# A change to a kernel

A Trainium2 kernel in raw Bass. Each change is traced through the code before it is run; then its result is given, and at the end why.

## The inputs

From the reference program:

~~~python
D_MODEL = 1024
BATCH = 1
SEQ = 1024
DEPTH = 2
DEC_BATCH = 1
DEC_SEQ = 32
PAST_LEN = 512
CHUNK = 64
Q_BLOCK = 128
N_PAIRS = DEPTH // 2
HEAD_DIM = 64
H_A = 4
DH_A = 64
A_W = H_A * 2 * DH_A
H_B = 8
B_LEFT = 8
REL_CLIP = 128
B_W = H_B * HEAD_DIM
H_C = 8
KV_C = 2
C_WINDOW = 128
C_LEFT = C_WINDOW // CHUNK
C_W = H_C * HEAD_DIM
C_KV = KV_C * HEAD_DIM
H_D = 8
D_W = H_D * HEAD_DIM
H_IDX = 4
D_IDX = 64
TOPK_MAX = 256
NUM_BUCKETS = 32
MAX_DISTANCE = 128
H_T5 = H_A + H_C + H_D
D_FF = -(-(8 * D_MODEL) // (3 * 256)) * 256
N_IN_EVEN = 3 * A_W + 3 * B_W
N_IN_ODD = C_W + 2 * C_KV + D_W + 2 * HEAD_DIM + H_IDX * D_IDX + D_IDX + H_IDX
D_MIX_EVEN = A_W + B_W
D_MIX_ODD = C_W + D_W
ALPHA = (2 * DEPTH) ** 0.25
BETA = (8 * DEPTH) ** -0.25
LN_EPS = 1e-5
NEG = -1e30
kernel_name = 'hybrid_chunk_streaming_encoder_step'
_drawn_inputs = setup_inputs
def setup_inputs(seed: int = 0) -> dict:
    key = jax.random.key(seed)
    ks = jax.random.split(key, 20)
    f32 = jnp.float32
    def nrm(k, shape, scale):
        return jax.random.normal(k, shape, f32) * scale
    b_win = min(B_LEFT * CHUNK, PAST_LEN)
    c_win = min(C_WINDOW, PAST_LEN)
    return {
        'x_prompt': nrm(ks[0], (BATCH, SEQ, D_MODEL), 1.0),
        'x_sample': nrm(ks[1], (DEC_BATCH, DEC_SEQ, D_MODEL), 1.0),
        'cache_a_kv': nrm(ks[2], (N_PAIRS, DEC_BATCH, PAST_LEN, 2, H_A, 2 * DH_A), 1.0),
        'cache_b_kv': nrm(ks[3], (N_PAIRS, DEC_BATCH, b_win, 2, H_B, HEAD_DIM), 1.0),
        'cache_c_kv': nrm(ks[4], (N_PAIRS, DEC_BATCH, c_win, 2, KV_C, HEAD_DIM), 1.0),
        'cache_d_kv': nrm(ks[5], (N_PAIRS, DEC_BATCH, PAST_LEN, 2, HEAD_DIM), 1.0),
        'cache_d_kidx': nrm(ks[6], (N_PAIRS, DEC_BATCH, PAST_LEN, D_IDX), 1.0),
        't5_table': nrm(ks[7], (NUM_BUCKETS, H_T5), 0.3),
        'w_in_even': nrm(ks[8], (N_PAIRS, D_MODEL, N_IN_EVEN), D_MODEL ** -0.5),
        'w_out_even': nrm(ks[9], (N_PAIRS, D_MIX_EVEN, D_MODEL), BETA * D_MIX_EVEN ** -0.5),
        'lambda_a': nrm(ks[10], (N_PAIRS, 4, DH_A), 0.1),
        'subln_a': 1.0 + nrm(ks[11], (N_PAIRS, 2 * DH_A), 0.02),
        'relb_b': nrm(ks[12], (N_PAIRS, 2 * REL_CLIP + 1, H_B), 0.3),
        'w_in_odd': nrm(ks[13], (N_PAIRS, D_MODEL, N_IN_ODD), D_MODEL ** -0.5),
        'w_out_odd': nrm(ks[14], (N_PAIRS, D_MIX_ODD, D_MODEL), BETA * D_MIX_ODD ** -0.5),
        'sinks_c': nrm(ks[15], (N_PAIRS, H_C), 0.5),
        'ln_g': 1.0 + nrm(ks[16], (DEPTH, 2, D_MODEL), 0.02),
        'ln_b': nrm(ks[17], (DEPTH, 2, D_MODEL), 0.02),
        'w_ffn_in': nrm(ks[18], (DEPTH, D_MODEL, 2 * D_FF), D_MODEL ** -0.5),
        'w_ffn_out': nrm(ks[19], (DEPTH, D_FF, D_MODEL), BETA * D_FF ** -0.5),
    }
def setup_inputs(seed=0):
    import zlib
    import numpy as np
    out = dict(_drawn_inputs(seed))
    spreads = {}
    factors = {'cache_b_kv': 3.058, 'subln_a': 23.114, 'relb_b': 8.0, 'sinks_c': 55.235}
    for name, (base, spread) in spreads.items():
        noise = np.random.default_rng([zlib.crc32(name.encode()), seed]).standard_normal(out[name].shape)
        drawn = base * np.exp(spread * noise) if base else spread * noise
        out[name] = __import__('jax').numpy.asarray(drawn.astype(out[name].dtype))
    for name, factor in factors.items():
        out[name] = (out[name] * factor).astype(out[name].dtype)
    return out
~~~

## The kernel

This version passes the check below. Parts that the changes do not touch are left out, as marked.

~~~python
import math
from contextlib import ExitStack
import numpy as np
import concourse.bass as bass
from concourse import mybir
F32 = mybir.dt.float32
F32R = mybir.dt.float32r
BF16 = mybir.dt.bfloat16
I32 = mybir.dt.int32
ALU = mybir.AluOpType
ACT = mybir.ActivationFunctionType
P = 128
D_MODEL, SEQ, DEC, PAST, DEPTH = 1024, 1024, 32, 512, 2
T = SEQ + DEC
KB = D_MODEL // P
CH = T // 3
NT = SEQ // P
# ... lines 18 to 26 left out
N_BUCKETS, MAX_DIST = 32, 128
# ... lines 28 to 32 left out
MAPS = 2
CACHE = {"A": PAST // P, "B": PAST // P, "C": 1, "D": PAST // P}
WINDOW = {"A": NT, "B": 5, "C": 2, "D": NT}
def tile_spec(kind, t):
    if t == NT:
        nk = CACHE[kind] * P + DEC
        return DEC, SEQ, SEQ, nk, (WINDOW[kind] - CACHE[kind] - 1) * P, NT
    j0 = max(0, t + 1 - WINDOW[kind])
    nk = (t + 1 - j0) * P
    return P, t * P, j0 * P, nk, WINDOW[kind] * P - nk, j0
def key_blocks(nk):
    return [(j * P, min(P, nk - j * P)) for j in range(-(-nk // P))]
def block_groups(nk):
    blocks = list(enumerate(key_blocks(nk)))
    return [blocks[a:a + 4] for a in range(0, len(blocks), 4)]
B_MAPS = {"A": 1, "B": 2, "C": 2, "D": 2}
P_MAPS = {"A": 1, "B": 2, "C": 2, "D": 2}
TM_ALL = [range(0, 4), range(4, 8), range(8, 9)]
INDEX_TILES = range(2, NT + 1)
# ... lines 52 to 55 left out
    _at += tile_spec("D", _t)[3]
MASK_W = _at
# ... lines 58 to 66 left out
N_IDX = len(INDEX_TILES)
# ... lines 68 to 72 left out
EV_KINDS = "AAAABBBB"
EV_LAST = len(EV_KINDS) - 1
TILES = NT + 1
EV_STEPS = TILES * len(EV_KINDS)
EV_CHUNKS = [(0, 3 * P), (3 * P, 3 * P), (6 * P, T - 6 * P)]
EV_TILES = [[0, 1, 2], [3, 4, 5], [6, 7, NT]]
# ... lines 79 to 87 left out
def prob_blocks(n):
    kind = EV_KINDS[n // TILES]
    nk = tile_spec(kind, n % TILES)[3]
    blocks = [(m, j) for m in range(P_MAPS[kind]) for j in range(len(key_blocks(nk)))]
    return [blocks[a:a + 4] for a in range(0, len(blocks), 4)]
def side_groups(n):
    g, t = n // TILES, n % TILES
    groups = []
# ... lines 96 to 105 left out
def transpose_order():
    order = [(what, 0, c) for c in range(3) for what in "kv"] + [("cache", 0, 0)]
    for n in range(EV_STEPS + 1):
        groups = range(len(prob_blocks(n - 1))) if n else []
# ... lines 110 to 113 left out
EV_T = {key: n for n, key in enumerate(transpose_order())}
def e_pos(j):
    return EV_HEAD.index(j) if j < TILES else j
def head_rows(p):
    return [("kv"[EV_HEAD[p - 1] // 3], 0, EV_HEAD[p - 1] % 3)] if 1 <= p <= 6 else []
def high_copies(q, i):
    return 6 * q + (i if i < 3 else i - 3) + 1
# ... lines 121 to 126 stand in the diff
OD_P = {job: p for p, job in enumerate(OD_JOBS)}
OD_JOB_STEPS = {2: (6, 7, 8), 3: (10, 11, 12), 4: (15, 16, 17), 5: (19, 20, 21), 6: (24, 25, 26), 7: (28, 30, 32),
                8: (38, 39, 40), 9: (47, 48, 49), 10: (56, 57, 58)}
OD_JOB_AT = {n: OD_P[u, c] for u, steps in OD_JOB_STEPS.items() for c, n in enumerate(steps)}
OD_HIGH_AT = {(n + 2 * c if u >= 8 else n): OD_P[u, c] for u, steps in OD_JOB_STEPS.items() for c, n in enumerate(steps)}
OD_STAGED = [p for p, (u, c) in enumerate(OD_JOBS) if OD_UNITS[u][0] != "C"]
OD_SPLIT = [p for p in OD_STAGED if OD_UNITS[OD_JOBS[p][0]][0] != "K"]
OD_PART = dict(units=len(OD_UNITS) + KB, jobs=len(OD_JOBS) + 3 * KB)
# ... lines 135 to 156 stand in the diff
    for n in range(OD_STEPS + 1):
        groups = range(len(od_blocks(n - 1))) if n else []
        order += [("p", n - 1, k) for k in groups if k < 2]
        order += od_side(n)
        order += [("p", n - 1, k) for k in groups if k >= 2]
    return order + [("o", OD_LAST, k) for k in (1, 2)]
OD_T = {key: n for n, key in enumerate(od_transpose_order())}
# ... lines 164 to 183 left out
BITS = 32
# ... lines 185 to 188 left out
    nk = tile_spec("D", t)[3]
# ... lines 190 to 205 left out
def build(nc, io):
    ctx = ExitStack()
    with ctx:
        def sb(name, shape, dt=F32, stack=ctx):
            return stack.enter_context(nc.sbuf_tensor(name, shape, dt))
        def sem(name):
            return ctx.enter_context(nc.semaphore(name))
        Xh, Xl = sb("Xh", [P, KB, T], F32R), sb("Xl", [P, KB, T], F32R)
# ... lines 214 to 257 left out
            lam_j = sb("lam_j", [P, HD], stack=s)
        with ExitStack() as s:
# ... lines 260 to 266 stand in the diff
                dProb = sb("dProb", [P, 2, MAPS, SEQ], stack=d)
# ... lines 268 to 274 stand in the diff
                for a in range(2):
                    oKT[a] = sb(f"oKT{a}", [P, SEQ + P + DEC], stack=d)
                cBias1 = sb("cBias1", [P, MAPS * 2 * P], stack=d)
            sb("odd_pad", [P, 2 * NT * P + MAPS * SEQ + 2 * MAPS * SEQ], stack=s)
            run = sb("run", [P, SEQ], stack=s)
            with ExitStack() as d:
                QI = sb("QI", [P, 2, T], stack=d)
# ... lines 282 to 311 left out
        ps = ctx.enter_context(nc.psum_tensor("ps", [P, 8, 512], F32))
# ... lines 313 to 318 left out
        o_park = nc.dram_tensor("o_park", [len(EV_KINDS), 2, P, T], F32).ap()
# ... lines 320 to 332 left out
        S = {n: sem(n) for n in names}
# ... lines 334 to 380 left out
        def x_group(g):
            t, half = g // 2, g % 2
# ... lines 383 to 413 left out
        def e_output(g, k):
# ... lines 415 to 418 left out
            return Xh[:, g, cols], Xl[:, g, cols]
        def o_tbank(key):
            return ps[:, 4 + OD_T[key] % 2, :].rearrange("p (j c) -> p j c", j=4)
        def o_evicted(key):
            return S[f"o_tev{OD_T[key] % 2}"], OD_T[key] // 2 + 1
        def o_unit_slot(u):
            return (BASE["OD"]["units"] + u) % 2
# ... lines 426 to 434 stand in the diff
            width = WINDOW[OD_KINDS[g]] * P
# ... lines 436 to 442 stand in the diff
            return ps[:, 6, n % 4 * P:n % 4 * P + P]
        def o_job_bank(p):
            return ps[:, 0 if p == len(OD_HEAD) - 1 else 7, :]
        def o_staged(p):
            return oStage[:, OD_STAGED.index(p) % 2, :]
# ... lines 448 to 461 left out
        def _(sp):
# ... lines 463 to 472 left out
            def even_layer():
# ... lines 474 to 524 left out
                def park_output(g, k):
# ... lines 526 to 528 left out
                    for half, buf in enumerate(e_output(g, k)):
                        sp.dma_start(o_park[g, half, :, cols], buf.bitcast(F32)).then_inc(S["e_ost"], 16)
# ... lines 531 to 573 left out
                sp.wait_ge(S["d_done"], e_jobs(EV_STEPS))
                for g in range(EV_LAST - 1):
                    sp.wait_ge(S["e_res"], 3 + g)
                    for half, buf in enumerate((Xh, Xl)):
                        sp.dma_start(buf[:, g, :].bitcast(F32), o_park[g, half]).then_inc(S["e_old"], 16)
# ... lines 579 to 581 left out
            def odd_layer():
# ... lines 583 to 588 left out
                def load_cache_d():
                    sp.wait_ge(S["acc"], d0("acc", 4 * N_IDX))
                    sp.wait_ge(S["stores"], d0("stores", 32))
                    c = io["cache_d_kv"][0, 0].rearrange("(t p) a d -> p t (a d)", p=P)
                    for half in range(2):
                        ts = slice(2 * half, 2 * half + 2)
# ... lines 595 to 603 stand in the diff
                    kind = OD_KINDS[q]
                    width = WINDOW[kind] * P
# ... lines 606 to 624 left out
                def park_output(g, k):
# ... lines 626 to 628 left out
                    for half, buf in enumerate(o_output(g, k)):
                        sp.dma_start(o_park[g, half, :, cols], buf.bitcast(F32)).then_inc(S["o_ost"], 16)
# ... lines 631 to 658 left out
                park_output(2, 0)
                load_unit(od, 10)
# ... lines 661 to 678 stand in the diff
                with sp.Fori(0, GROUPS) as i:
                    at = At(f"F{l}", i)
# ... lines 681 to 697 left out
        def _(pool):
# ... lines 699 to 708 left out
            def split_unit(at, n):
# ... lines 710 to 718 left out
                if old >= 0:
                    pool.wait_ge(S["d_done"], at0("jobs", end[old]))
                elif not (isinstance(at.i, int) and at.i == 0):
                    pool.wait_ge(S["d_done"], at0("jobs", end[old + per["units"]] - per["jobs"]))
# ... lines 723 to 734 left out
            def slots_free(phase):
                pool.wait_ge(S["d_done"], At(phase)("jobs"))
            def even_layer():
# ... lines 738 to 776 left out
                def residual(k):
                    pool.tensor_tensor(Y[:, k, :], Xh[:, k, :].bitcast(F32), Xl[:, k, :].bitcast(F32), ALU.add).then_inc(S["e_res"], 1)
# ... lines 779 to 796 left out
            def odd_layer():
                ln, d0 = At("LN1"), At("D0")
                steps = [0]
                def split(u):
                    n, slot = BASE["OD"]["units"] + u, o_unit_slot(u)
                    pool.wait_ge(w_loaded[slot], n // 2 * 32)
                    if u < 2:
                        pool.wait_ge(S["d_done"], d0("jobs", 6 if u == 0 else 9))
                    else:
                        pool.wait_ge(S["d_done"], o_jobs({0: 6, 1: 5}.get(u - 2, 3 * (u - 1))))
# ... lines 807 to 835 left out
                def residual(k):
                    pool.tensor_tensor(Y[:, k, :], Xh[:, k, :].bitcast(F32), Xl[:, k, :].bitcast(F32), ALU.add).then_inc(S["o_res"], 1)
# ... lines 838 to 846 left out
                pool.wait_ge(S["acc"], d0("acc", 4 * N_IDX))
# ... lines 848 to 855 left out
                split(7)
                split(8)
# ... lines 858 to 867 stand in the diff
            def split_ffn(l):
                slots_free(f"F{l}")
# ... lines 870 to 884 left out
        def _(pe):
# ... lines 886 to 892 left out
            def product(at, unit, n, c, rows=P):
# ... lines 894 to 897 left out
                mm.then_inc(S["d_done"], 1)
# ... lines 899 to 915 left out
            def even_layer():
                ev = At("EV")
                def x_transposes(c):
                    pe.wait_ge(x_loaded[c], 16 * 3)
                    for g in range(6 * c, 6 * c + 6):
                        t, half = g // 2, g % 2
# ... lines 922 to 932 left out
                def job(j, part):
                    q, i = j // TILES, j % TILES
                    u = 3 * q + i // 3
                    if part.start == 0:
                        if i % 3 == 0:
                            ready(ev, u)
                        if q == 0 and i < 6:
                            pe.wait_ge(S["t_ev"], 6 * (i % 3 + 1))
                        p = e_pos(j)
                        old = p - 3 if p <= TILES else p - 1
                        if old >= 0:
                            pe.wait_ge(S["e_kt"], old + 1)
                    first, n = EV_CHUNKS[i % 3]
                    for k in part:
                        mm = three(e_job_bank(j)[:, 0:n], e_unit_slot(u), k, Xh[:, k, first:first + n], Xl[:, k, first:first + n],
                                   k == 0, k == KB - 1)
                    if part.stop == KB:
                        mm.then_inc(S["d_done"], 1)
                def score(n, m):
# ... lines 952 to 972 left out
                def prob_transposes(n, k):
                    if k == 0:
                        if EV_KINDS[n // TILES] == "A":
                            pe.wait_ge(S["e_probs"], n + 1)
                        else:
                            pe.wait_ge(S["e_exps"], MAPS * (n + 1))
                    bank_free(("p", n, k))
                    for b, (m, j) in enumerate(prob_blocks(n)[k]):
                        tr = pe.transpose(e_tbank(("p", n, k))[:, b, :], e_prob(n, m)[:, j * P:(j + 1) * P], ident[:, :])
                    tr.then_inc(S["e_t"], 1)
                def values(n, k):
# ... lines 984 to 997 left out
                    last = len(key_blocks(nk)) - 1
# ... lines 999 to 1028 left out
                def side(n):
                    for what, g, k in side_groups(n):
                        if what in "kv":
                            row_transposes(what, g, k)
                        elif what == "cache":
                            cache_transposes(g)
                        else:
                            output_transposes(g, k)
# ... lines 1037 to 1045 left out
                for n in range(EV_STEPS + 1):
                    groups = len(prob_blocks(n - 1)) if n else 0
# ... lines 1048 to 1098 left out
            def ffn(l):
                def up(at, n, c, first):
# ... lines 1101 to 1112 left out
                    mm.then_inc(S["d_done"], 1)
                def group(at, first):
# ... lines 1115 to 1125 left out
                    for j in range(3 * KB):
# ... lines 1127 to 1138 left out
                        mm.then_inc(S["d_done"], 1)
# ... lines 1140 to 1143 left out
            def odd_layer():
# ... lines 1145 to 1148 left out
                def job(p, part):
                    u, c = OD_JOBS[p]
                    if part.start == 0:
                        if c == 0:
                            ready(od, u)
                        if p:
                            pe.wait_ge(S["o_kt"], p)
                    first, n = EV_CHUNKS[c]
                    for k in part:
                        mm = three(o_job_bank(p)[:, 0:n], o_unit_slot(u), k, Xh[:, k, first:first + n], Xl[:, k, first:first + n],
                                   k == 0, k == KB - 1)
                    if part.stop == KB:
                        mm.then_inc(S["d_done"], 1)
                def index_scores(n):
                    t = INDEX_TILES[n]
                    nq, q0, k0, nk, _, _ = tile_spec("D", t)
                    for h in range(4):
# ... lines 1166 to 1169 left out
                        for a in range(0, nk, 512):
                            w = min(512, nk - a)
                            mm = pe.matmul(index_bank(e)[0:nq, a:a + w], QI[hs, h // 2, q0:q0 + nq],
# ... lines 1173 to 1179 stand in the diff
                    if n >= back:
                        pe.wait_ge(S["o_soft"], MAPS * (n - back) + m + 1)
                    if m == 0 and t % 3 == 0:
                        p = OD_P[OD_QUERIES[g], t // 3]
                        if kind == "C":
                            pe.wait_ge(S["o_kt"], p + 1)
                        else:
                            pe.wait_ge(S["o_lo"], OD_SPLIT.index(p) + 1)
                    if m == 0 and t == 0 and kind == "C" and g % 2 == 0:
                        pe.wait_ge(S["o_hi"], OD_STAGED.index(OD_P[3 * (g // 2), 2]) + 1)
                    if m == 0 and t == NT:
                        sem, k = o_evicted(("cache", g // 2 if kind == "C" else 2, 0))
# ... lines 1192 to 1198 left out
                    else:
                        masked = t in MASK_AT
                        if masked and m == 0:
                            pe.wait_ge(S["o_mask"], MASK_ORDER.index(t) + 1)
# ... lines 1203 to 1212 left out
                def prob_transposes(n, k):
                    if k == 0:
                        pe.wait_ge(S["o_exps"], MAPS * (n + 1))
                    bank_free(("p", n, k))
                    for b, (m, j) in enumerate(od_blocks(n)[k]):
# ... lines 1218 to 1224 stand in the diff
                        if n >= 4:
                            pe.wait_ge(S["o_onorm"], n - 3)
                        if t == 0:
                            for c in range(3):
                                sem, b = o_evicted(("kv", 3 * (g // 2) if kind == "C" else 5, c))
                                pe.wait_ge(sem, b)
                    sem, c = o_evicted(("p", n, k))
                    pe.wait_ge(sem, c)
                    last = len(key_blocks(nk)) - 1
                    for b, (m, j) in enumerate(od_blocks(n)[k]):
                        mm = pe.matmul(o_out(n)[:, HD * m:HD * m + HD], o_probT(n)[:, 4 * k + b, :], o_values(g)[:, v0 + j, HD:P],
                                       start=(j == 0), stop=(j == last))
# ... lines 1237 to 1246 left out
                def cache_transposes(i):
                    pe.wait_ge(S[f"o_cache{i}"], 32)
                    bank_free(("cache", i, 0))
                    rows = [oV[i][:, NT, 0:HD]] if i < 2 else [dV[:, NT + t, 0:HD] for t in range(PAST // P)]
                    for b, src in enumerate(rows):
# ... lines 1252 to 1258 stand in the diff
                    tr.then_inc(S["o_t"], 1)
                def side(n):
                    for what, g, k in od_side(n):
                        if what == "kv":
                            row_transposes(g, k)
                        elif what == "cache":
                            cache_transposes(g)
                        else:
                            output_transposes(g, k)
                for n in range(N_IDX):
                    index_scores(n)
                    if n < len(OD_HEAD):
                        job(n, range(KB))
                pe.wait_ge(S["relu"], d0("relu", 4 * N_IDX))
# ... lines 1273 to 1280 stand in the diff
                    if n in OD_JOB_AT:
                        job(OD_JOB_AT[n], range(0, KB // 2))
                    for k in range(min(2, groups)):
                        prob_transposes(n - 1, k)
                    if n in OD_JOB_AT:
                        job(OD_JOB_AT[n], range(KB // 2, KB))
# ... lines 1287 to 1292 stand in the diff
                    output_transposes(OD_LAST, k)
                pe.wait_ge(S["o_old"], 32 * OD_LAST)
                for k in range(3):
                    sem, n = o_evicted(("o", OD_LAST, k))
                    pe.wait_ge(sem, n)
                for o in range(3 * KB):
# ... lines 1299 to 1307 left out
                    mm.then_inc(S["d_done"], 1)
# ... lines 1309 to 1344 left out
        def _(act):
# ... lines 1346 to 1353 left out
            def rows_out(at, g, tiles, dst, first, cols=P):
                act.wait_ge(S["t_done"], at("tgroups", g + 1))
                rows = DEC if tiles[0] == NT else P
                act.activation(dst[0:rows, first:first + len(tiles), :], t_bank(at, g)[0:rows, 0:len(tiles), 0:cols], ACT.Copy).then_inc(S["t_ev"], 1)
            def count_below(part):
                act.wait_ge(S["trial"], part + 1)
                for t in ACT_TILES:
                    n = INDEX_TILES.index(t)
                    nq, _, _, nk, _, _ = tile_spec("D", t)
                    cols = slice(MASK_AT[t], MASK_AT[t] + nk)
                    act.activation(sel_mask[0:nq, cols], acc_s[0:nq, cols], ACT.Sign, bias=trial[0:nq, n:n + 1].bitcast(F32), scale=-1.0,
                                   accum_out=n_found[0:nq, n:n + 1]).then_inc(S["counted"], 1)
# ... lines 1366 to 1374 left out
            def even_layer():
# ... lines 1376 to 1397 left out
                def job_high(j):
                    q, i = j // TILES, j % TILES
                    c = i % 3
                    first, n = EV_CHUNKS[c]
                    src = e_staged(j)[:, 0:n]
                    if i // 3 == 1:
                        return
                    act.wait_ge(S["e_kt"], e_pos(j) + 1)
                    for m in range(MAPS):
                        if i < 3:
                            for a, w, col in e_key_columns(c):
                                ins = act.activation(eK[q % 2][own[0], m, col:col + w], src[own[m], a:a + w], ACT.Copy)
                        else:
                            for half in range(2):
                                ins = act.activation(eQH[own[half], m, first:first + n], src[own[m]], ACT.Copy)
                    ins.then_inc(S["e_hi"], 1)
                def token_rows(what, q, c):
                    act.wait_ge(S["e_t"], EV_T[what, q, c] + 1)
                    tiles = key_tiles(EV_KINDS[q], c) if what == "k" else EV_TILES[c]
                    stores, buf, new = ("e_kst", eKtm, NT) if what == "k" else ("e_vst", eV[q % 2], NT + PAST // P)
# ... lines 1418 to 1445 left out
                def side(n):
                    for what, g, k in side_groups(n):
                        if what in "kv":
                            token_rows(what, g, k)
                        elif what == "cache":
                            cache_keys(g)
                        else:
                            output_high(g, k)
                def prob_rows(n, k):
                    act.wait_ge(S["e_t"], EV_T["p", n, k] + 1)
                    b = len(prob_blocks(n)[k])
                    act.activation(eProbT[:, 4 * k:4 * k + b, :], e_tbank(("p", n, k))[:, 0:b, :], ACT.Copy)\
                        .then_inc(e_evicted(("p", n, k))[0], 1)
                def exps(n):
                    g, t = n // TILES, n % TILES
                    nq, nk = tile_spec(EV_KINDS[g], t)[0], tile_spec(EV_KINDS[g], t)[3]
                    act.wait_ge(S["e_soft"], MAPS * (n + 1))
                    for m in range(MAPS):
                        pr = e_prob(n, m)[0:nq, 0:nk]
                        act.activation(pr, pr, ACT.Exp, bias=eNm[0:nq, t, m:m + 1], scale=-1.0,
                                       accum_out=eSm[0:nq, t, m:m + 1]).then_inc(S["e_exps"], 1)
                def output_rows(n):
                    g, t = n // TILES, n % TILES
                    nq = DEC if t == NT else P
                    act.wait_ge(S["e_rcp"], n + 1)
                    act.wait_ge(S["e_pv"], n + 1)
                    if EV_KINDS[g] == "A":
                        rc = eRc[0:nq, t, 0:1]
                        act.activation(eO[0:nq, g % 2, t, :], e_out(n)[0:nq], ACT.Copy, scale=rc)
                        act.activation(eJunk[0:nq, :], e_out(n)[0:nq], ACT.Square, scale=rc,
                                       accum_out=eSsq[0:nq, g % 2, t:t + 1]).then_inc(S["e_onorm"], 1)
                        return
                    act.activation(eO[0:nq, g % 2, t, own[0]], e_out(n)[0:nq, own[0]], ACT.Copy, scale=eRc[0:nq, t, 0:1])
                    act.activation(eO[0:nq, g % 2, t, own[1]], e_out(n)[0:nq, own[1]], ACT.Copy,
                                   scale=eRc[0:nq, t, 1:2]).then_inc(S["e_onorm"], 1)
# ... lines 1481 to 1497 left out
                for n in range(EV_STEPS + 1):
                    groups = len(prob_blocks(n - 1)) if n else 0
# ... lines 1500 to 1568 left out
            def odd_layer():
# ... lines 1570 to 1573 left out
                    nq, _, _, nk, _, _ = tile_spec("D", t)
# ... lines 1575 to 1580 left out
                def job_copy(p):
# ... lines 1582 to 1590 left out
                    if at >= 2:
# ... lines 1592 to 1595 left out
                        if old in OD_SPLIT:
                            act.wait_ge(S["o_lo"], OD_SPLIT.index(old) + 1)
                    act.wait_ge(S["d_done"], o_jobs(p + 1))
                    act.activation(o_staged(p)[:, 0:n], src, ACT.Copy, scale=HD ** -0.5 if what == "D" else 1.0).then_inc(S["o_kt"], 1)
                def job_high(p):
                    u, c = OD_JOBS[p]
                    first, n = EV_CHUNKS[c]
                    what, a = OD_UNITS[u]
                    if what == "C":
                        return
                    src = o_staged(p)
                    act.wait_ge(S["o_kt"], p + 1)
                    if what == "D":
                        for m in range(MAPS):
                            ins = act.activation(dQH[own[m], m, first:first + n], src[own[m], 0:n], ACT.Copy)
                    else:
                        keys = oKT[a] if what == "K" else dKK
                        for half in range(2):
                            for at, w, col in o_key_columns(u, c):
                                ins = act.activation(keys[own[half], col:col + w], src[own[0], at:at + w], ACT.Copy)
                    ins.then_inc(S["o_hi"], 1)
                def token_rows(u, c):
                    act.wait_ge(S["o_t"], OD_T["kv", u, c] + 1)
                    what, a = OD_UNITS[u]
                    buf, new = (oV[a], NT + 1) if what == "K" else (dV, NT + PAST // P)
# ... lines 1621 to 1634 left out
                def output_high(g, k):
                    act.wait_ge(S["o_t"], OD_T["o", g, k] + 1)
                    if g == OD_LAST:
                        act.wait_ge(S["o_res"], 1)
                    elif 3 * g + k >= 1:
                        act.wait_ge(S["o_ost"], 32 * (3 * g + k))
# ... lines 1641 to 1643 left out
                def side(n):
                    for what, g, k in od_side(n):
                        if what == "kv":
                            token_rows(g, k)
                        elif what == "cache":
                            cache_keys(g)
                        else:
                            output_high(g, k)
                def prob_rows(n, k):
                    act.wait_ge(S["o_t"], OD_T["p", n, k] + 1)
                    b = len(od_blocks(n)[k])
# ... lines 1655 to 1665 stand in the diff
                    if kind == "C":
                        for m in range(MAPS):
                            h = MAPS * g + m
# ... lines 1669 to 1679 stand in the diff
                    act.activation(oO[0:nq, t, own[0]], o_out(n)[0:nq, own[0]], ACT.Copy, scale=oRc[0:nq, t, 0:1])
                    act.activation(oO[0:nq, t, own[1]], o_out(n)[0:nq, own[1]], ACT.Copy,
                                   scale=oRc[0:nq, t, 1:2]).then_inc(S["o_onorm"], 1)
                for n in range(N_IDX):
                    index_relu(n)
                    if n < len(OD_HEAD) - 1:
                        job_copy(n)
                        job_high(n)
                act.wait_ge(S["acc"], d0("acc", 4 * N_IDX))
                act.wait_ge(S["stores"], d0("stores", 32))
                token_rows(0, 0)
                token_rows(0, 1)
                job_copy(len(OD_HEAD) - 1)
# ... lines 1693 to 1701 stand in the diff
                    if n < OD_STEPS:
# ... lines 1703 to 1719 stand in the diff
            act.wait_ge(S["vec_ld"], 16 * 4)
            layer_norm("LN0", 0)
# ... lines 1722 to 1724 left out
            new = SEQ + PAST
            act.wait_ge(S["ln_lo"], At("LN1")("ln_lo", 3))
            for n, (unit, c) in enumerate(D0_JOBS):
                act.wait_ge(S["d_done"], at("jobs", n + 1))
# ... lines 1729 to 1757 left out
        def _(dve):
# ... lines 1759 to 1772 left out
            def select_update(part):
# ... lines 1774 to 1778 left out
                if part < BITS:
                    dve.tensor_scalar(trial[:, :], threshold[:, :], 1 << (BITS - 1 - part), None, ALU.bitwise_xor).then_inc(S["trial"], 1)
# ... lines 1781 to 1784 left out
                    nq, _, _, nk, _, _ = tile_spec("D", t)
# ... lines 1786 to 1791 left out
                nq, _, _, nk, _, _ = tile_spec("D", t)
# ... lines 1793 to 1823 left out
                dve.scalar_tensor_tensor(out=mask, in0=acc, scalar=th, in1=cs, op0=ALU.is_lt, op1=ALU.add).then_inc(S["o_mask"], 1)
# ... lines 1825 to 1836 left out
            def even_layer():
# ... lines 1838 to 1931 left out
                def side(n):
                    for what, g, k in side_groups(n):
                        if what == "cache":
                            cache_low(g)
                        elif what == "o":
                            output_low(g, k)
# ... lines 1938 to 1961 left out
                for o in range(3 * KB):
                    m, c = o // 3, o % 3
                    cs = slice(c * CH, (c + 1) * CH)
                    dve.wait_ge(S["d_done"], e_jobs(EV_STEPS + o + 1))
# ... lines 1966 to 2001 left out
            def ffn(l):
                def group(at, first):
                    for b in range(2):
                        for c in range(3):
                            cs = slice(c * CH, (c + 1) * CH)
                            dve.wait_ge(S["d_done"], at("jobs", (2 * c + 1 if first and b == 0 else 6 * b + 3 + c) + 1))
# ... lines 2008 to 2011 left out
                    for j in range(3 * KB):
                        m, c = j // 3, j % 3
                        cs = slice(c * CH, (c + 1) * CH)
                        dve.wait_ge(S["d_done"], at("jobs", 12 + j + 1))
# ... lines 2016 to 2025 left out
            def odd_layer():
                own = [slice(0, HD), slice(HD, P)]
                steps = [0]
                def link(ins):
                    steps[0] += 1
# ... lines 2031 to 2037 stand in the diff
                        dve.wait_ge(S["o_bok"], g + 1)
                    for m in range(MAPS):
                        dve.wait_ge(S["o_scores"], MAPS * n + m + 1)
                        dve.memset(carry[0:1, MAPS * t + m:MAPS * t + m + 1], 0.0)
                        if n >= 2 and m == 0:
                            dve.wait_ge(S["o_t"], OD_T["p", n - 2, len(od_blocks(n - 2)) - 1] + 1)
                            dve.memset(carry[32:33, MAPS * t + m:MAPS * t + m + 1], 0.0)
                        h = MAPS * g + m
                        dve.tensor_tensor_reduce(o_prob(n, m)[0:nq, 0:nk], o_score(n, m)[0:nq, 0:nk],
# ... lines 2047 to 2053 stand in the diff
                        dve.wait_ge(S["o_sink"], n + 1)
                        link(dve.tensor_tensor(oSm[0:nq, t, :], oSm[0:nq, t, :], oRr[0:nq, t, :], ALU.add))
                    dve.reciprocal(oRc[0:nq, t, :], oSm[0:nq, t, :]).then_inc(S["o_rcp"], 1)
                def job_low(p):
# ... lines 2058 to 2062 left out
                    dve.wait_ge(S["o_hi"], OD_STAGED.index(p) + 1)
# ... lines 2064 to 2083 left out
                def side(n):
                    for what, g, k in od_side(n):
                        if what == "cache" and g == 2:
                            cache_low()
                        elif what == "o":
                            output_low(g, k)
                dve.wait_ge(S["stores"], At("D0")("stores", 32))
                for n in range(OD_STEPS):
# ... lines 2092 to 2102 stand in the diff
                            if k == 0:
                                select_start()
# ... lines 2105 to 2107 left out
                        elif what == "last":
# ... lines 2109 to 2116 left out
                dve.wait_ge(S["o_res"], KB)
                for o in range(3 * KB):
                    m, c = o // 3, o % 3
                    cs = slice(c * CH, (c + 1) * CH)
                    dve.wait_ge(S["d_done"], o_jobs(len(OD_JOBS) + o + 1))
# ... lines 2122 to 2135 left out
                nq, _, _, nk, _, _ = tile_spec("D", t)
# ... lines 2137 to 2154 left out
def t5_onehot():
    rel = np.arange(VEC) - (NEAR - 1)
    half, exact = N_BUCKETS // 2, N_BUCKETS // 4
# ... lines 2158 to 2188 left out
~~~

## The check

Each version is built for the chip and then run in the instruction-level simulator with its race detector on. The run must end, and the outputs must be finite and agree with the reference within bounds. A version can fail by a data race, a semaphore race, a deadlock, NaN or inf, wrong values, a read of memory that it has not written, or a refusal by the build. The simulator fills memory that was never written with NaN and refuses most reads of bytes that still belong to an earlier tile.

## Change 1, to the kernel above

~~~diff
--- before.py
+++ after.py
@@ -121,6 +121,10 @@
 OD_KINDS = "CCCCDDDD"
 OD_LAST = len(OD_KINDS) - 1
 OD_STEPS = TILES * len(OD_KINDS)
+OD_D = OD_KINDS.index("D")
+OD_SEQ = [(g, t) for g in range(len(OD_KINDS)) for t in range(TILES)]
+OD_POS = {key: n for n, key in enumerate(OD_SEQ)}
+OD_C = OD_D * TILES
 OD_UNITS = [("K", 0), ("C", 0), ("C", 1), ("K", 1), ("C", 2), ("KD", 0), ("C", 3), ("D", 0), ("D", 1), ("D", 2), ("D", 3)]
 OD_HEAD = [(0, 0), (0, 1), (1, 0), (1, 1), (1, 2), (0, 2)]
 OD_JOBS = OD_HEAD + [(u, c) for u in range(2, len(OD_UNITS)) for c in range(3)]
@@ -135,22 +139,21 @@
 OD_QUERIES = [OD_UNITS.index((kind, OD_KINDS[:g].count(kind))) for g, kind in enumerate(OD_KINDS)]
 OD_ROWS = {n + 1: ("kv", u, c) for u in (3, 5) for c, n in enumerate(OD_JOB_STEPS[u])}
 OD_CACHE = {OD_JOB_STEPS[3][2] + 2: 1, OD_JOB_STEPS[5][2] + 2: 2}
+EARLY, LATE = [7, 3, 4, 5, 6], [0, 1, 2]
 def od_blocks(n):
-    kind = OD_KINDS[n // TILES]
-    nk = tile_spec(kind, n % TILES)[3]
-    blocks = [(m, j) for m in range(P_MAPS[kind]) for j in range(len(key_blocks(nk)))]
+    g, t = OD_SEQ[n]
+    nk = tile_spec(OD_KINDS[g], t)[3]
+    blocks = [(m, j) for m in range(MAPS) for j in range(len(key_blocks(nk)))]
     return [blocks[a:a + 4] for a in range(0, len(blocks), 4)]
+OD_OUT = {OD_POS[g, tiles[-1]] + 3: (g, k) for g in range(len(OD_KINDS)) for k, tiles in enumerate(TM_ALL)}
 def od_side(n):
-    g, t = n // TILES, n % TILES
     groups = []
     if n in OD_ROWS:
         groups.append(OD_ROWS[n])
     if n in OD_CACHE:
         groups.append(("cache", OD_CACHE[n], 0))
-    if n < OD_STEPS and t == 5:
-        groups.append(("o", g, 0))
-    if n < OD_STEPS and t in (1, 2) and g > 0:
-        groups.append(("o", g - 1, t))
+    if n < OD_STEPS and n in OD_OUT:
+        groups.append(("o", *OD_OUT[n]))
     return groups
 def od_transpose_order():
     order = [("kv", 0, c) for c in range(3)] + [("cache", 0, 0)]
@@ -260,7 +263,8 @@
             oBias0 = sb("oBias0", [P, MAPS * SEQ], stack=s)
             oStage = sb("oStage", [P, 2, 3 * P], stack=s)
             acc_s = sb("acc_s", [P, MASK_W], stack=s)
-            sb("y_pad", [P, KB * T - MAPS * SEQ - 6 * P - MASK_W], stack=s)
+            cProbT = [sb("cProbT0", [P, 4, P], stack=s), None]
+            sb("y_pad", [P, KB * T - MAPS * SEQ - 10 * P - MASK_W], stack=s)
             with ExitStack() as d:
                 dProbT = sb("dProbT", [P, 2 * NT, P], stack=d)
                 dBias1 = sb("dBias1", [P, MAPS * SEQ], stack=d)
@@ -268,7 +272,7 @@
             with ExitStack() as d:
                 oKT, oV = [None] * 2, [None] * 2
                 cProb = sb("cProb", [P, 2, MAPS, 2 * P], stack=d)
-                cProbT = sb("cProbT", [P, 4, P], stack=d)
+                cProbT[1] = sb("cProbT1", [P, 4, P], stack=d)
                 for a in (1, 0):
                     oV[a] = sb(f"oV{a}", [P, NT + 2, P], stack=d)
                 cQT = sb("cQT", [P, T], stack=d)
@@ -426,9 +430,9 @@
         def o_jobs(p):
             return BASE["OD"]["jobs"] + p
         def o_prob(n, m):
-            return (cProb if OD_KINDS[n // TILES] == "C" else dProb)[:, n % 2, m, :]
+            return (cProb if OD_KINDS[OD_SEQ[n][0]] == "C" else dProb)[:, n % 2, m, :]
         def o_probT(n):
-            return cProbT if OD_KINDS[n // TILES] == "C" else dProbT
+            return cProbT[n % 2] if OD_KINDS[OD_SEQ[n][0]] == "C" else dProbT
         def o_values(g):
             return oV[g // 2] if OD_KINDS[g] == "C" else dV
         def o_bias(g, m):
@@ -436,7 +440,7 @@
             rows = oBias0 if g % 2 == 0 else (cBias1 if OD_KINDS[g] == "C" else dBias1)
             return rows[:, m * width:(m + 1) * width]
         def o_score(n, m):
-            if OD_KINDS[n // TILES] == "C":
+            if OD_KINDS[OD_SEQ[n][0]] == "C":
                 return ps[:, 2 * m + n % 2, :]
             return ps[:, 2 * m:2 * m + 2, :].rearrange("p a b -> p (a b)")
         def o_out(n):
@@ -595,9 +599,9 @@
                         sp.dma_start(dV[:, NT + ts.start:NT + ts.stop, :], c[:, ts, :]).then_inc(S["o_cache2"], 16)
                 def load_bias_rows(q):
                     if q >= 2:
-                        sp.wait_ge(S["o_soft"], MAPS * TILES * (q - 1))
-                    if q == OD_KINDS.index("D") + 1:
-                        last = TILES * OD_KINDS.index("D") - 1
+                        sp.wait_ge(S["o_soft"], MAPS * (OD_POS[q - 2, NT] + 1))
+                    if q == OD_D + 1:
+                        last = OD_C - 1
                         sp.wait_ge(S["o_t"], OD_T["p", last, len(od_blocks(last)) - 1] + 1)
                         sp.wait_ge(S["o_pv"], last + 1)
                         sp.wait_ge(S["o_kst"], 96)
@@ -661,18 +665,25 @@
                 load_bias_rows(4)
                 park_output(2, 1)
                 park_output(2, 2)
+                def load_parked(g):
+                    sp.wait_ge(S["o_res"], (EARLY + LATE).index(g) + 1)
+                    for half, buf in enumerate((Xh, Xl)):
+                        sp.dma_start(buf[:, g, :].bitcast(F32), o_park[g, half]).then_inc(S["o_old"], 16)
                 for g in range(3, OD_LAST):
                     park_output(g, 0)
                     load_unit(od, g + 8)
                     if g < OD_LAST - 1:
                         load_bias_rows(g + 2)
+                    else:
+                        sp.wait_ge(S["d_done"], o_jobs(len(OD_JOBS)))
+                        sp.wait_ge(S["o_ost"], 16 * 6 * g)
+                        for k in EARLY[1:-1]:
+                            load_parked(k)
                     park_output(g, 1)
                     park_output(g, 2)
                 sp.wait_ge(S["o_ost"], 16 * 6 * OD_LAST)
-                for g in range(OD_LAST):
-                    sp.wait_ge(S["o_res"], 2 + g)
-                    for half, buf in enumerate((Xh, Xl)):
-                        sp.dma_start(buf[:, g, :].bitcast(F32), o_park[g, half]).then_inc(S["o_old"], 16)
+                for g in [OD_LAST - 1, *LATE]:
+                    load_parked(g)
                 for u in range(OD_LAST + 8, len(OD_UNITS) + KB):
                     load_unit(od, u)
             def load_ffn(l):
@@ -858,10 +869,14 @@
                 for q in range(4, 8):
                     fill_bias(q)
                     split(q + 5)
-                pool.wait_ge(S["o_soft"], MAPS * TILES * OD_LAST)
+                    if q == 6:
+                        pool.wait_ge(S["o_mask"], N_IDX)
+                        for k in EARLY:
+                            residual(k)
+                pool.wait_ge(S["o_soft"], MAPS * (OD_POS[OD_LAST - 1, NT] + 1))
                 pool.wait_ge(S["o_kst"], 96)
                 pool.wait_ge(S["o_lo"], len(OD_SPLIT))
-                for k in [OD_LAST, *range(OD_LAST)]:
+                for k in LATE:
                     residual(k)
                 for u in range(13, len(OD_UNITS) + KB):
                     split(u)
@@ -1173,7 +1188,7 @@
                                            KI[hs, k0 + a:k0 + a + w], start=True, stop=True)
                         mm.then_inc(S["scores"], 1)
                 def score(n, m):
-                    g, t = n // TILES, n % TILES
+                    g, t = OD_SEQ[n]
                     kind = OD_KINDS[g]
                     nq, q0, k0, nk, _, _ = tile_spec(kind, t)
                     back = 2 if kind == "C" else 1
@@ -1218,7 +1233,7 @@
                         tr = pe.transpose(o_tbank(("p", n, k))[:, b, :], o_prob(n, m)[:, j * P:(j + 1) * P], ident[:, :])
                     tr.then_inc(S["o_t"], 1)
                 def values(n, k):
-                    g, t = n // TILES, n % TILES
+                    g, t = OD_SEQ[n]
                     kind = OD_KINDS[g]
                     nk, v0 = tile_spec(kind, t)[3], tile_spec(kind, t)[5]
                     if k == 0:
@@ -1252,7 +1267,7 @@
                         tr = pe.transpose(o_tbank(("cache", i, 0))[0:HD, b, :], src, ident[:, :])
                     tr.then_inc(S["o_t"], 1)
                 def output_transposes(g, k):
-                    pe.wait_ge(S["o_onorm"], TILES * g + TM_ALL[k][-1] + 1)
+                    pe.wait_ge(S["o_onorm"], OD_POS[g, TM_ALL[k][-1]] + 1)
                     bank_free(("o", g, k))
                     for b, t in enumerate(TM_ALL[k]):
                         tr = pe.transpose(o_tbank(("o", g, k))[:, b, :], oO[:, t, :], ident[:, :])
@@ -1273,8 +1288,21 @@
                 for c in range(3):
                     row_transposes(0, c)
                 cache_transposes(0)
-                for n in range(OD_STEPS + 1):
-                    groups = len(od_blocks(n - 1)) if n else 0
+                for m in range(MAPS):
+                    score(0, m)
+                for n in range(OD_C):
+                    if n + 1 < OD_C:
+                        score(n + 1, 0)
+                        score(n + 1, 1)
+                    if n:
+                        prob_transposes(n - 1, 0)
+                    if n in OD_JOB_AT:
+                        job(OD_JOB_AT[n], range(KB))
+                    side(n)
+                    if n >= 2:
+                        values(n - 2, 0)
+                for n in range(OD_C, OD_STEPS + 1):
+                    groups = len(od_blocks(n - 1))
                     if n < OD_STEPS:
                         score(n, 0)
                         score(n, 1)
@@ -1287,6 +1315,8 @@
                     side(n)
                     for k in range(2, groups):
                         prob_transposes(n - 1, k)
+                    if n == OD_C:
+                        values(n - 2, 0)
                     for k in range(groups):
                         values(n - 1, k)
                 for k in (1, 2):
@@ -1655,11 +1685,11 @@
                     act.activation(o_probT(n)[:, 4 * k:4 * k + b, :], o_tbank(("p", n, k))[:, 0:b, :], ACT.Copy)\
                         .then_inc(o_evicted(("p", n, k))[0], 1)
                 def exps(n):
-                    g, t = n // TILES, n % TILES
+                    g, t = OD_SEQ[n]
                     kind = OD_KINDS[g]
                     nq, nk = tile_spec(kind, t)[0], tile_spec(kind, t)[3]
-                    act.wait_ge(S["o_soft"], MAPS * (n + 1))
                     for m in range(MAPS):
+                        act.wait_ge(S["o_soft"], MAPS * n + m + 1)
                         pr = o_prob(n, m)[0:nq, 0:nk]
                         act.activation(pr, pr, ACT.Exp, bias=oNm[0:nq, t, m:m + 1], scale=-1.0,
                                        accum_out=oSm[0:nq, t, m:m + 1]).then_inc(S["o_exps"], 1)
@@ -1669,11 +1699,11 @@
                             ins = act.activation(oRr[0:nq, t, m:m + 1], sinks[0:nq, h:h + 1], ACT.Exp, bias=oNm[0:nq, t, m:m + 1])
                         ins.then_inc(S["o_sink"], 1)
                 def output_rows(n):
-                    g, t = n // TILES, n % TILES
+                    g, t = OD_SEQ[n]
                     nq = DEC if t == NT else P
                     if g and t % 4 == 0:
                         act.wait_ge(S["o_t"], OD_T["o", g - 1, t // 4] + 1)
-                    if n == NT:
+                    if (g, t) == (0, NT):
                         act.wait_ge(S["o_zero"], 4)
                     act.wait_ge(S["o_rcp"], n + 1)
                     act.wait_ge(S["o_pv"], n + 1)
@@ -1693,9 +1723,22 @@
                 job_high(len(OD_HEAD) - 1)
                 token_rows(0, 2)
                 cache_keys(0)
-                for n in range(OD_STEPS + 1):
-                    groups = len(od_blocks(n - 1)) if n else 0
-                    if n == TILES * OD_KINDS.index("D") + 1:
+                for n in range(OD_C):
+                    exps(n)
+                    if n < BITS:
+                        count_below(n)
+                    if n:
+                        prob_rows(n - 1, 0)
+                    if n >= 2:
+                        output_rows(n - 2)
+                    if n in OD_JOB_AT:
+                        job_copy(OD_JOB_AT[n])
+                    if n in OD_HIGH_AT:
+                        job_high(OD_HIGH_AT[n])
+                    side(n)
+                for n in range(OD_C, OD_STEPS + 1):
+                    groups = len(od_blocks(n - 1))
+                    if n == OD_C + 1:
                         act.wait_ge(S["o_kst"], 96)
                     for k in range(min(2, groups)):
                         prob_rows(n - 1, k)
@@ -1703,17 +1746,14 @@
                         exps(n)
                     if n in OD_JOB_AT:
                         job_copy(OD_JOB_AT[n])
-                    if n >= BITS:
-                        side(n)
+                    side(n)
                     for k in range(2, groups):
                         prob_rows(n - 1, k)
                     if n in OD_HIGH_AT:
                         job_high(OD_HIGH_AT[n])
-                    if n:
-                        output_rows(n - 1)
-                    if n < BITS:
-                        count_below(n)
-                        side(n)
+                    if n == OD_C:
+                        output_rows(n - 2)
+                    output_rows(n - 1)
                 for k in (1, 2):
                     output_high(OD_LAST, k)
                 end_phase()
@@ -2031,7 +2071,7 @@
                     ins.then_inc(S["o_dve"], 1)
                     dve.wait_ge(S["o_dve"], steps[0])
                 def maxima(n):
-                    g, t = n // TILES, n % TILES
+                    g, t = OD_SEQ[n]
                     kind = OD_KINDS[g]
                     nq, _, _, nk, b0, _ = tile_spec(kind, t)
                     if t == 0:
@@ -2047,7 +2087,7 @@
                                                  o_bias(g, m)[0:nq, b0:b0 + nk], -1.0, neg_sinks[0:nq, h:h + 1] if kind == "C" else -NEG,
                                                  ALU.add, ALU.min, oNm[0:nq, t, m:m + 1]).then_inc(S["o_soft"], 1)
                 def weights(n):
-                    g, t = n // TILES, n % TILES
+                    g, t = OD_SEQ[n]
                     nq = tile_spec(OD_KINDS[g], t)[0]
                     dve.wait_ge(S["o_exps"], MAPS * (n + 1))
                     if OD_KINDS[g] == "C":
@@ -2092,11 +2132,11 @@
                     maxima(n)
                     if n:
                         weights(n - 1)
-                    if 1 <= n <= BITS:
+                    if 1 <= n <= OD_C:
                         side(n - 1)
                     if n - 1 in OD_HIGH_AT:
                         job_low(OD_HIGH_AT[n - 1])
-                    if n >= BITS:
+                    if n >= OD_C:
                         side(n)
                     for what, k in SELECT_AT.get(n, []):
                         if what == "round":
~~~

### Trace

1. Hunks in order.
- Constants: `OD_D`=4, `OD_SEQ`, `OD_POS`, `OD_C`=36 (TILES 9, OD_STEPS 72).
- `EARLY`/`LATE`, `od_blocks` via `OD_SEQ`; `OD_OUT` moves output transposes to position+3.
- `cProbT0` goes into the `s` stack, `y_pad` shrinks by 4P, `cProbT1` takes the old `cProbT` place.
- Accessors `o_prob`, `o_probT`, `o_score` go through `OD_SEQ`.
- SP: `load_bias_rows` waits are rewritten; `load_parked` loads 3, 4, 5 during g=6.
- Pool: `residual` is split into EARLY at q==6 and LATE at the end.
- PE: the C loop puts score one step ahead and values two steps behind; at n==36 it drains `values(34)`.
- ACT: `exps` waits per map; in the C loop the order is exps, count_below, prob_rows(n-1), output_rows(n-2), jobs, side.
- DVE: the side shift ends at `OD_C` instead of BITS.

2. Transpose numbering. C tiles have at most 2 key blocks, so 2 maps give 4 blocks and one group. `od_transpose_order` lists p(n-1), then `od_side(n)`; PE does `prob_transposes(n - 1, 0)`, then `side(n)`. `OD_OUT` keys are 9g+6, 9g+10, 9g+11. For g=7 they are 69, 73, 74; the last two fall outside and are the closing `for k in (1, 2)`. The order agrees.

3. Can side(n) stall PE for ever? `output_transposes` at position+3 needs `o_onorm` of that position. `output_rows(pos)` runs on ACT at step pos+2 and needs `values(pos)`, issued by PE at step pos+2. Example g=0, k=0: pos 3, values(3) at step 5, transposes at step 6. At step 11, p(10), kv and o(0,2) are issued; o needs p(10)'s bank evicted, which ACT does before output_rows(9). No cycle appears here.

4. Scores ahead. score(9,0), at PE step 8, needs job (2,0), issued at step 6. score(18) at step 17 needs job (4,0) of step 15; score(27) at step 26 needs step 24. score(26) at step 25 needs cache 1 of step 14. Does score(0,0) overwrite bank 0 before job 5 is copied? `pe.wait_ge(S["o_hi"], OD_STAGED.index(OD_P[3 * (g // 2), 2]) + 1)` waits on job 5's high copy, which follows its bank copy. Closed.

5. `cQT` reuse. Job (2,2) at PE step 8 follows score(8), and the ACT copy waits on that job's `d_done`. The Trainium skill's TensorE page says matmuls complete in program order, so the reads of tiles 6 to 8 are finished.

6. `cProbT` parity. prob_rows(n-1) writes slot (n-1)%2, last read by values(n-3) at PE step n-1. ACT waits for p(n-1), which PE issues later. Closed by `act.wait_ge(S["o_t"], OD_T["p", n, k] + 1)`.

7. Space. In `s`, oBias0 is 2048 floats, oStage 768, acc_s 4768, cProbT0 512; y_pad loses the same 512. cProbT1 replaces an equal buffer. No growth.

8. Early residuals. With the printed tiles overlaid on Y at its start, cProbT0 lies at floats 7584..8095, inside Y[:, 7] (7392..8447), and rows 3 to 7 otherwise cover only acc_s and padding. Can residual(7) overwrite cProbT0 before values(34)? Pool runs `split(11)` first, which waits for `o_jobs(30)`; the 30th job is issued at PE step 49, after values(34) at step 36. acc_s is covered by `pool.wait_ge(S["o_mask"], N_IDX)`; the line choosing the mask's destination is left out.

9. SP early loads. Buffers 3, 4, 5 need `o_res` 2, 3, 4; all jobs are waited for, so X is no longer read. Is `o_ost` 576 ambiguous with park(6,0) outstanding? `output_high(6, 0)` itself waits for 32*18=576 before that park can start. `o_old` totals 7*32=224, which PE waits for. Row 7 is the first residual, matching `act.wait_ge(S["o_res"], 1)`.

10. count_below now precedes job_high. ACT step n waits for trial n+1. If DVE gives round n at step n, DVE needs only ACT step n-1 and exps. `SELECT_AT`'s definition is left out, so nothing is rested on it.

11. The C/D change. dProbT overlays cProb and cProbT1. The first write, prob_rows(36), waits for p(36), issued after values(35). score(36) waits for o_soft of step 35 before writing banks 0 and 2. Both hold.

12. Bank 6. `return ps[:, 6, n % 4 * P:n % 4 * P + P]` puts four output slots in one PSUM bank. The slot guard is `if n >= 4: pe.wait_ge(S["o_onorm"], n - 3)`. It protects the same slot only, so values(n) may start while output_rows(n-1), n-2 and n-3 are unfinished. What separated these before? In the old ACT loop, output_rows(n-1) ended step n and prob_rows(n) opened step n+1. values(n) waits for the eviction of p(n), and ACT is strict FIFO, so the read of bank 6 preceded the next write.

13. Does the new order keep that? Take n=10. ACT: exps(10), count_below(10), prob_rows(9), output_rows(8). PE step 10 ends with values(8). PE step 11: score(12) needs o_soft of 10; prob_transposes(10) needs exps(10), already before count_below; side(11) needs output_rows(7) and eviction p(10), so that step may be separated. Take n=12: PE step 13 does score(14), prob_transposes(12), then the kv side, then values(11). A plain step is n=16: PE step 17 issues score(18), p(16), a job, then values(15). Its waits are the eviction p(15), from prob_rows(15) at ACT step 16, and `o_onorm` 12. ACT issues output_rows(14) after prob_rows(15). Nothing makes values(15) wait for output_rows(14).

14. Could another wait order them? p(16)'s bank needs an eviction two transposes back, p(14). The job at step 17 waits for the copy of step 16's job, which ACT issues after output_rows(14), so n=16 is ordered after all. Correction: use a step without job or side, such as n=2. PE step 3: score(4) needs o_soft of 2, p(2) needs exps(2), values(1) needs prob_rows(1). ACT step 2: exps(2), count_below(2), prob_rows(1), output_rows(0). No `od_side(3)`, no job at 3. values(1) writes columns 128..255 of bank 6 while output_rows(0) reads columns 0..127, unordered.

15. Is the overlap real? count_below delays ACT, so PE can be parked on prob_rows(1)'s increment with values(0) already done. That increment releases values(1) on PE just as ACT starts output_rows(0). The Trainium skill's PSUM page says two engines on the same bank and quadrant collide even at disjoint columns. Steps 3, 4 and 5 repeat it.

16. Forecast: waits, aliases and counts otherwise close on the printed lines. The unordered PE write and ACT read of bank 6 are introduced by putting prob_rows(n-1) before output_rows(n-2), and first arise at values(1). A PSUM bank conflict is the likely first failure; the doubt is whether the detector counts disjoint columns of a bank.

Verdict before the run: it fails with a data race (chance of passing: 42 in 100).

### Result

The version failed with a data race.

~~~text
PsumBankConflict: PSUM bank conflict (core 0): PE WRITE(ps) and the earlier Activation READ(ps) both use PSUM bank 6, partitions 0-31, and nothing orders them: the earlier instruction is Activation instruction #1113 and engine PE is only synchronized with Activation instructions through #1111.
Prior Instruction I-14651 : ACT Activation out=[dt.float32@oO_set+64:[[1152, 128], [1, 64]]] in=[dt.float32@ps_set+3136:[[4096, 128], [1, 64]], 0, dt.float32@oRc_set+1:[[18, 128], [1, 1]], 0] func=ActivationFunctionType.Copy  update:S[o_onorm]++1
Current Instruction I-8114 :  PE Matmult wait:S[o_tev1]>=3 out=[dt.float32@ps_set+3200:[[4096, 128], [1, 64]]] in=[dt.float32@oV0_set+64:[[1280, 128], [1, 64]], dt.float32@cProbT1_set:[[512, 128], [1, 128]]] start_tensor_calc=True stop_tensor_calc=False tile_size=(128, 128) tile_position=(0, 0) 
~~~

## Trying a fix

Step 14 found this fault: the matmul writing `ps_set+3200` from `oV0_set` and `cProbT1_set` is `values(1)`, and the read of `ps_set+3136` is `output_rows(0)`. The repair must order consecutive outputs in bank 6 whichever slot they use; the `o_onorm` wait in `values` also covers `values(35)`.

~~~diff
--- before.py
+++ after.py
@@ -1238,6 +1238,6 @@
                     nk, v0 = tile_spec(kind, t)[3], tile_spec(kind, t)[5]
                     if k == 0:
-                        if n >= 4:
-                            pe.wait_ge(S["o_onorm"], n - 3)
+                        if n:
+                            pe.wait_ge(S["o_onorm"], n)
                         if t == 0:
                             for c in range(3):
~~~

Waiting for `o_onorm` n puts `output_rows(n - 1)` before every write of `values(n)`, at the C/D change too. No cycle arises on the printed lines: that read needs `values(n - 1)` and `prob_rows(n)`, whose transposes PE issues earlier. No space or count changes. A pass is expected; the doubt is a second fault in left-out lines, such as the selection rounds or the memory under the early residuals. Chance of passing: 75 in 100.

The patched version passed the check.

The pass confirms that the added order removes the conflict in the simulator and that no second fault showed; the patched version was not run on a chip. It cures the fault: `values(n)` now starts after `output_rows(n - 1)`, and it gives up the overlap of those two. The early residuals, the score lead and the later `values` of the change stay. The try's claim that the read needs `prob_rows(n)` fits the C steps only: from `values(36)` on, ACT issues `output_rows(n - 1)` before `prob_rows(n)`, and no cycle arises there either.

## Why change 1 failed

The deciding rule is on the Trainium skill's PSUM page: two engines in one bank and quadrant collide even at disjoint columns. Before the change, `output_rows(n - 1)` stood ahead of `prob_rows(n, ...)` on ACT, so the eviction wait in `values(n)` covered the read; the new C loop puts it behind, and `n - 3` alone guards only a slot's reuse. A chip would be harmed whenever the two overlap: error 1004 and wrong reads (not run).

The trace in hindsight. The forecast was right. Step 14 decided it: it names `values(1)` against `output_rows(0)`, with correct columns.

False steps:
- Step 3, "runs on ACT at step pos+2" and "issued by PE at step pos+2": from position 35 on, both come at step pos+1; its conclusion stands.
- Step 12, "`output_rows(n-1)` ended step n": for n < 32 `count_below(n)` and `side(n)` followed; the order it relies on still holds.
- Step 13, "side(11) needs output_rows(7)": o(0,2) waits for `OD_POS[0, 8] + 1` = 9, so `output_rows(8)`. Its "Nothing makes values(15) wait" is withdrawn in step 14.
- Step 14, "an eviction two transposes back, p(14)": o(1,0) is issued at step 15 after p(14), so two back from p(16) is o(1,0).
- Step 15, "Steps 3, 4 and 5 repeat it": PE step 3 is the pair already named. PE steps 4 and 5 repeat it; at PE step 6, o(0,0) waits for `output_rows(3)` before `values(4)`.

The failing run settles step 16's doubt: disjoint columns of a bank count. Step 8's mask destination and step 10's `SELECT_AT` are on left-out lines; the patched version's pass showed no fault there.

To carry over. When a reordering puts a PSUM read after the copy whose increment releases the matmul, check every live slot of that bank, not only reuse of the same slot: a matmul must be ordered against another engine's access to any slot in the same bank and quadrant.
